# A change to a kernel

A Trainium2 kernel in raw Bass. Each change is traced through the code before it is run; then its result is given, and at the end why.

## The inputs

From the reference program:

~~~python
D_MODEL = 1024
BATCH = 1
SEQ = 512
DEPTH = 2
DEC_BATCH = 8
DEC_SEQ = 8
PAST_LEN = 4096
PAGE_SIZE = 128
N_MIXERS = 2
N_MLSTM = (DEPTH + 1) // 2
N_S5 = DEPTH // 2
M_HEADS = 8
QK_DIM = D_MODEL // 2
V_DIM = D_MODEL
DK = QK_DIM // M_HEADS
DV = V_DIM // M_HEADS
MLSTM_CHUNK = 64
IN_COLS = 2 * QK_DIM + 2 * V_DIM + 2 * M_HEADS
S5_GROUP = 16
S5_GROUPS = D_MODEL // S5_GROUP
S5_STATE = 64
DT_MIN = 0.001
DT_MAX = 0.1
D_FF = 4 * D_MODEL
EPS = 1e-6
kernel_name = "mlstm_s5_hybrid_decode_step"
~~~

The reference program's inputs, by name, type and shape:

~~~text
x_prompt: float32 [1, 512, 1024]
x_sample: float32 [8, 8, 1024]
state_mlstm_C: float32 [1, 8, 8, 64, 128]
state_mlstm_n: float32 [1, 8, 8, 64]
state_mlstm_m: float32 [1, 8, 8]
state_s5_re: float32 [1, 8, 64, 64]
state_s5_im: float32 [1, 8, 64, 64]
norm_mix_g: float32 [2, 1024]
norm_ffn_g: float32 [2, 1024]
norm_final_g: float32 [1024]
mlstm_w_in: float32 [1, 1024, 3088]
mlstm_b_i: float32 [1, 8]
mlstm_b_f: float32 [1, 8]
mlstm_head_norm_g: float32 [1, 1024]
mlstm_w_out: float32 [1, 1024, 1024]
s5_lambda_re: float32 [1, 64, 64]
s5_lambda_im: float32 [1, 64, 64]
s5_log_dt: float32 [1, 64]
s5_b_re: float32 [1, 64, 64, 16]
s5_b_im: float32 [1, 64, 64, 16]
s5_c_re: float32 [1, 64, 16, 64]
s5_c_im: float32 [1, 64, 16, 64]
s5_d: float32 [1, 1024]
s5_w_glu: float32 [1, 1024, 2048]
ffn_w_up: float32 [2, 1024, 4096]
ffn_w_down: float32 [2, 4096, 1024]
~~~

## The kernel

This version passes the check below. Parts that the changes do not touch are left out, as marked.

~~~python
from contextlib import ExitStack
import numpy as np
import concourse.bass as bass
from concourse import mybir
ALU = mybir.AluOpType
ACT = mybir.ActivationFunctionType
F32 = mybir.dt.float32
F32R = mybir.dt.float32r
P = 128
D = 1024
KT = D // P
B = 8
T = 8
TS = B * T
L = 512
N = TS + L
HN = N // 2
COLS = N // T
# ... lines 19 to 24 left out
FF = 4
G = 64
GC = 16
SP = 64
GP = G // 2
# ... lines 30 to 37 left out
I_FFN = (33, 113)
I_GLU = 97
HID0 = (8, 48)
N_SLABS = 177
V_MIX0, V_MIX1, V_FFN0, V_FFN1, V_FIN, V_HEAD, V_SKIP = range(7)
def build(nc, x_prompt, x_sample, st_C, st_n, st_m, st_re, st_im, g_mix, g_ffn, g_fin, w_in, b_i, b_f,
          g_head, w_out, lam_re, lam_im, log_dt, b_re, b_im, c_re, c_im, s5_d, w_glu, w_up, w_down,
          y_prompt, y_sample, p_C, p_n, p_m, p_re, p_im, s_C, s_n, s_m, s_re, s_im):
# ... lines 46 to 51 stand in the diff
    slab_up = [w_up[l].rearrange("(k p) c -> p k c", p=P) for l in range(2)]
    slab_down = [w_down[l].rearrange("(f k p) c -> p f k c", p=P, k=KT) for l in range(2)]
    ctx = ExitStack()
    with ctx:
        def sb(name, shape, dt=F32, stack=None):
            return (stack or ctx).enter_context(nc.sbuf_tensor(name, shape, dt))
# ... lines 58 to 62 left out
        acc = sb("acc", [P, N])
        sqb = sb("sqb", [P, N])
        ident = sb("ident", [P, P])
# ... lines 66 to 69 left out
        cT = sb("cT", [P, 2, GP, GC])
# ... lines 71 to 74 left out
        gs = sb("gs", [8, 32])
# ... lines 76 to 81 left out
        with ExitStack() as late_taps:
            late = sb("late", [P, 2, KT, N], stack=late_taps)
# ... lines 84 to 111 left out
        with ExitStack() as s5_mem:
            EC = sb("EC", [P, GP, SP], stack=s5_mem)
            ES = sb("ES", [P, GP, SP], stack=s5_mem)
            bb = sb("bb", [P, 2, GP, GC], stack=s5_mem)
            PW = sb("PW", [P, 3, T + 1, GP], stack=s5_mem)
            CA = sb("CA", [P, 2, GP, T + 1, GC], stack=s5_mem)
            CT = CA[:].rearrange("p r g j c -> p (r g j c)")
            srow = sb("srow", [P, 4, P], stack=s5_mem)
            prow = sb("prow", [2 * GP, P], stack=s5_mem)
            h0 = sb("h0", [P, 2, B, GP], stack=s5_mem)
            with ExitStack() as ffn_mem:
                rbuf = sb("rbuf", [P, N], stack=ffn_mem)
                tbuf = sb("tbuf", [P, N], stack=ffn_mem)
                qbuf = sb("qbuf", [P, N], stack=ffn_mem)
                braw = sb("braw", [P, 2, GP, GC], stack=ffn_mem)
                braw_row = braw[:, 1].rearrange("p g c -> p (g c)")
                dsel = braw_row[:, 96:112]
                dterm = braw[:, 0, 0:KT, :]
# ... lines 130 to 137 stand in the diff
                hP = sb("hP", [P, 2, GP], stack=s5_run)
                R2 = sb("R2", [P, COLS], stack=s5_run)
            with ExitStack() as glu_mem:
                gbuf = sb("gbuf", [P, N], stack=glu_mem)
                sbuf = sb("sbuf", [P, N], stack=glu_mem)
# ... lines 143 to 151 left out
        with ExitStack() as s5_a:
            U2 = sb("U2", [P, G, COLS], stack=s5_a)
            with ExitStack() as un_mem:
                unat = sb("unat", [P, KT, N], stack=un_mem)
            GT = sb("GT", [P, 2, 8, P], stack=s5_a)
            MT = sb("MT", [P, 2, 8, P], stack=s5_a)
            hN = sb("hN", [P, 2, B, GP], stack=s5_a)
# ... lines 159 to 165 stand in the diff
        with ExitStack() as fin_mem:
            xf = sb("xf", [P, KT, N], stack=fin_mem)
            ybuf = sb("ybuf", [P, NB, D], stack=fin_mem)
        finished = [ys] + [ybuf[:, i] for i in range(NB)]
        ps = ctx.enter_context(nc.psum_tensor("ps", [P, 8, 512], F32))
# ... lines 171 to 178 left out
        def sems(names):
            return [ctx.enter_context(nc.semaphore(n)) for n in names.split()]
        (x_in, vec_in, lam_in, craw_in, nrow_in, gate_in, b_in, st5_in) = sems(
            "x_in vec_in lam_in craw_in nrow_in gate_in b_in st5_in")
        (dve_step, act_step, pool_step) = sems(
            "dve_step act_step pool_step")
        (const_done, xt_done, x_ready, vec_pe, vec_ready, lam_pe, lam_act, lam_dve, craw_pe, craw_ready) = sems(
            "const_done xt_done x_ready vec_pe vec_ready lam_pe lam_act lam_dve craw_pe craw_ready")
        (whi_done, w_ready, slab_done) = sems(
            "whi_done w_ready slab_done")
        (sq_done, sq0_done, sq7_done, acc_done, xhi_done, xg_ready, stat_done, rms_done, R_ready) = sems(
            "sq_done sq0_done sq7_done acc_done xhi_done xg_ready stat_done rms_done R_ready")
        (scaled, squared, hhi_done, hid_ready) = sems(
            "scaled squared hhi_done hid_ready")
        (gate_pe, gate_act, am_ready, q4_clear, q4_ready, m_ready, dec_rhs, tk_pe, ex_ready) = sems(
            "gate_pe gate_act am_ready q4_clear q4_ready m_ready dec_rhs tk_pe ex_ready")
        (att_const, kv_done, kv_act, kv_dve, osig_act, osig_ready, us_done, us_arg, us_exp, es_ready) = sems(
            "att_const kv_done kv_act kv_dve osig_act osig_ready us_done us_arg us_exp es_ready")
        (u_done, s_done, exp_done, p_done, p_masked) = sems(
            "u_done s_done exp_done p_done p_masked")
        (qblk_ready, ncol_ready, pv_done, ot_act, ot_ready, ssq_done, ms_ready, rstd_ready, htok_ready,
         ht_done, hf_ready) = sems(
            "qblk_ready ncol_ready pv_done ot_act ot_ready ssq_done ms_ready rstd_ready htok_ready ht_done "
            "hf_ready")
        (kws_ready, upa_done, upb_done, cb_done, c_new, n_pe, n_rows) = sems(
            "kws_ready upa_done upb_done cb_done c_new n_pe n_rows")
        (bb_done, pool_pre, taps_done, kt_act, taps_set, taps_out, h0_act) = sems(
# ... lines 206 to 220 stand in the diff
            def link(self, ins):
                self.n += 1
                ins.then_inc(self.own, 1)
                self.eng.wait_ge(self.own, self.n)
        def load_slab(sp, base, j, src):
# ... lines 226 to 228 left out
            sp.dma_start(raw[:, s], src).then_inc(raw_in[s], 16)
        def split_hi(act, base, j):
# ... lines 231 to 233 left out
            act.wait_ge(raw_in[s], 16 * (base // 2 + 1) + 16 * j)
            nc.scalar.activation(whi[:, s], raw[:, s], ACT.Copy).then_inc(whi_done, 1)
        def split_lo(dve, base, j):
            s = base % 2
            dve.wait_ge(whi_done, base + 1 + 2 * j)
            nc.vector.tensor_tensor(wlo[:, s], raw[:, s], whi[:, s].bitcast(F32),
                                    ALU.subtract).then_inc(w_ready, 1)
        def product(pe, base, j, rhs, ready=None, ks=range(KT)):
            s = base % 2
            hi, lo = rhs
            if 0 in ks:
                pe.wait_ge(w_ready, base + 1 + 2 * j)
                if base >= 2:
                    pe.wait_ge(ps_free[s], base // 2 + j)
            for k in ks:
                if ready:
                    pe.wait_ge(ready[0], ready[1] + k + 1)
                for n, (w, a) in enumerate(((whi, hi), (whi, lo), (wlo, hi))):
                    for c in range(2):
                        last = nc.tensor.matmul(ps[:, 2 * s + c, 0:HN], w[:, s, k, :],
                                                a[:, k, c * HN:(c + 1) * HN],
                                                start=(k == 0 and n == 0), stop=(k == KT - 1 and n == 2))
            if KT - 1 in ks:
                last.then_inc(slab_done, 1)
# ... lines 258 to 276 left out
        def wait_x(eng, stage, q, j=0):
            if stage == 0:
                eng.wait_ge(x_ready, q + 1)
            else:
                base, step = X_SLABS[stage]
                base += step * q
                eng.wait_ge(ps_free[base % 2], base // 2 + 1 + step * j)
# ... lines 284 to 288 left out
        def prep_lo(dve, k, n, v):
            dve.wait_ge(xhi_done, KT * n + 1 + k)
            nc.vector.scalar_tensor_tensor(tile(xg_lo, k), tile(x, k), gain(v, k), tile(xg_hi, k).bitcast(F32),
                                           ALU.mult, ALU.subtract).then_inc(xg_ready, 1)
        sq0 = (sqb[:], qkvo[:, 23])
        ACC0 = (0, 8, 16, 23, 31, 38)
        def square_sums(pool, stage):
            n0 = ACC0[stage]
            if stage:
                wait_x(pool, stage, 0)
                nc.gpsimd.tensor_tensor(acc[:], x[:, 0], x[:, 0], ALU.mult).then_inc(acc_done, 1)
            for k in range(1, ACC0[stage + 1] - n0):
                pool.wait_ge(acc_done, n0 + k)
                if stage:
                    wait_x(pool, stage, k)
                    nc.gpsimd.tensor_tensor(sqb[:], x[:, k], x[:, k], ALU.mult).then_inc(sq_done, 1)
                    pool.wait_ge(sq_done, n0 - KT - (stage - 1) + k)
                    sq = sqb[:]
                else:
                    pool.wait_ge(sq0_done, k)
                    sq = sq0[k % 2]
                nc.gpsimd.tensor_tensor(acc[:], acc[:], sq, ALU.add).then_inc(acc_done, 1)
# ... lines 311 to 317 stand in the diff
        OFF = [0, 512, 1024, 896]
        block = ctx.enter_context(nc.Block())
        @block.sync
        def _(sp):
# ... lines 322 to 330 left out
            with nc.allow_non_contiguous_dma(reason="80 numbers"):
                sp.dma_start(gs[:, M0:M0 + B], st_m[0].rearrange("b h -> h b")).then_inc(gate_in, 16)
                sp.dma_start(gs[:, BI:BI + 1], b_i.rearrange("a h -> h a")).then_inc(gate_in, 16)
                sp.dma_start(gs[:, BF:BF + 1], b_f.rearrange("a h -> h a")).then_inc(gate_in, 16)
# ... lines 335 to 347 left out
            def load_state(h):
# ... lines 349 to 351 left out
                else:
                    sp.wait_ge(c_out[s], 16 * 3 * (h // 2))
                for b2 in range(2):
                    sp.dma_start(Cst[b2 * DK:(b2 + 1) * DK, s, :, 0:DV],
                                 st_C[0, b2::2, h].rearrange("b d e -> d b e")).then_inc(c_in[s], 16)
# ... lines 357 to 359 left out
            with nc.allow_non_contiguous_dma(reason="72 numbers"):
                sp.dma_start(s_m[0].rearrange("b h -> h b"), gs[:, MPT:MPT + B]).then_inc(out_done, 16)
                sp.dma_start(p_m[0].rearrange("b h -> h b"), gs[:, MPT + B:MPT + B + 1]).then_inc(out_done, 16)
            for h in range(H):
                s = h % 2
                sp.wait_ge(c_new, h + 1)
                for b2 in range(2):
                    sp.dma_start(s_C[0, b2::2, h].rearrange("b d e -> d b e"),
                                 Cst[b2 * DK:(b2 + 1) * DK, s, :, 0:DV]).then_inc(c_out[s], 16)
                sp.dma_start(p_C[0, 0, h], CP[:, s, :]).then_inc(c_out[s], 16)
# ... lines 370 to 378 left out
            def ffn_loads(l):
                up, down = I_FFN[l], I_FFN[l] + 8
# ... lines 381 to 395 left out
                with sp.Fori(0, 4) as j:
                    for q in range(2):
                        load_slab(sp, down + 48 + q, j, slab_down[l][:, FF - 1, :, bass.ds(q * P + j * (2 * P), P)])
            sp.wait_ge(out_done, 16 * 11)
            for s in range(2):
                sp.wait_ge(c_out[s], 16 * 3 * 4)
            for ri, a in enumerate((b_re, b_im)):
                for g2 in range(2):
                    sp.dma_start(braw[g2 * SP:(g2 + 1) * SP, ri],
                                 a[0].rearrange("(a b) p c -> b p a c", b=2)[g2]).then_inc(b_in, 16)
            for hf in range(2):
                for ri, a in enumerate((st_re, st_im)):
                    sp.dma_start(srow[:, 2 * ri + hf, :],
# ... lines 409 to 427 stand in the diff
                    sp.wait_ge(taps_set, 1)
                    sp.dma_start(d_taps.rearrange("(k p) c -> p k c", p=P), ktap[:]).then_inc(taps_out, 16)
            load_u(1)
            def load_taps(k):
                s = k % 2
                if 2 <= k < KT - 2:
                    sp.wait_ge(sy_done, k - 1)
                for i in range(T):
                    sp.dma_start(taps_of[k][i * GC:(i + 1) * GC],
                                 d_taps[k * P:(k + 1) * P, i * GC:i * GC + P].rearrange("(g c) m -> c g m", c=GC)).then_inc(mt_in[s] if k < KT - 2 else late_in[s], 16)
# ... lines 438 to 443 stand in the diff
            def fetch_y(n):
                sp.wait_ge(y2_out[n % 2], 16 * T * (n // 2 + 1))
                for k in groups[n]:
                    if k >= 2:
                        sp.wait_ge(gel_done, k - 1)
                    if k == 1:
                        sp.wait_ge(r2_pe, 1)
                    sp.dma_start(yn[k % 2], d_y[k * P:(k + 1) * P].rearrange("p t b -> p (t b)")).then_inc(yn_in[k % 2], 16)
            for n, group in enumerate(groups):
# ... lines 453 to 458 stand in the diff
                    sp.dma_start(d_y[first * P:(last + 1) * P].rearrange("(g c) t b -> t c g b", c=GC)[i],
                                 U2[i * GC:(i + 1) * GC, 8 * first:8 * last + 8, :]).then_inc(y2_out[n % 2], 16)
                fetch_y(n)
            for i in range(2):
                load_slab(sp, I_GLU + 2 + i, 0, slab_glu[:, :, P + D * (1 - i):2 * P + D * (1 - i)])
            sp.wait_ge(ssend_rows, 1)
            for hf in range(2):
                for ri, a in enumerate((s_re, s_im)):
                    sp.dma_start(a[0].rearrange("b (a g) p -> (b a) (g p)", g=2)[hf * P:(hf + 1) * P],
                                 srow[:, 2 * ri + hf, :]).then_inc(out_done, 16)
            for ri, a in enumerate((p_re, p_im)):
                sp.dma_start(a[0, 0].rearrange("(a g) p -> a (g p)", g=2), prow[ri * GP:(ri + 1) * GP, :]).then_inc(out_done, 16)
# ... lines 471 to 481 left out
            sp.wait_ge(c_out[0], 16 * 3 * 4)
            sp.wait_ge(c_out[1], 16 * 3 * 4)
        @block.gpsimd
        def _(pool):
# ... lines 486 to 517 left out
            for h in range(H):
                nc.gpsimd.tensor_scalar(qkvo[:, 16 + h], qkvo[:, 16 + h], 1.0, 0.5, ALU.add, ALU.mult).then_inc(osig_ready, 1)
# ... lines 520 to 527 left out
            def n_column(h):
                pool.wait_ge(c_in[h % 2], 32 * (h // 2 + 1))
# ... lines 530 to 532 left out
            nc.gpsimd.tensor_tensor(es, es, Msk[:].unsqueeze(1).to_broadcast([TS, H, TS]), ALU.mult).then_inc(es_ready, 1)
# ... lines 534 to 545 left out
            def keys(h):
# ... lines 547 to 554 left out
                nc.gpsimd.tensor_tensor(Kblk[:, s], Kws[0:TS, s, 0, :].unsqueeze(1).to_broadcast([TS, B, DK]),
                                        MB[:].unsqueeze(2).to_broadcast([TS, B, DK]), ALU.mult).then_inc(kws_ready, 1)
# ... lines 557 to 583 left out
            for s in range(2):
                pool.wait_ge(c_out[s], 16 * 3 * 4)
            pool.wait_ge(hid_ready, 8)
# ... lines 587 to 590 left out
            while n < SP:
                step = [t[:, :, n - 1:n].to_broadcast([P, GP, n]) for t in (EC, ES)]
                tmp = [CT[:, i * GP * 32:i * GP * 32 + GP * n].rearrange("p (g c) -> p g c", c=n) for i in range(2)]
# ... lines 594 to 599 left out
            for m in (1, 2, 4):
                step = [PW[:, i, m:m + 1, :].to_broadcast([P, m, GP]) for i in range(2)]
                tmp = [ptmp[:, i, 0:m * GP].rearrange("p (m g) -> p m g", m=m) for i in range(2)]
# ... lines 603 to 606 left out
            tmp = [ptmp[:, i, 0:GP * GC].rearrange("p (g c) -> p g c", g=GP) for i in range(2)]
# ... lines 608 to 610 left out
            own.link(nc.gpsimd.tensor_tensor(dsel, braw_row[:, 64:80], braw_row[:, 80:96], ALU.add))
            own.link(nc.gpsimd.tensor_tensor(dterm, dsel.unsqueeze(1).to_broadcast([P, KT, GC]),
                                             vec[:, V_SKIP, :].unsqueeze(2).to_broadcast([P, KT, GC]), ALU.mult))
            for k in range(KT):
                g = slice(4 * k, 4 * k + 4)
                c = [cT[:, ri, g, :].unsqueeze(2).to_broadcast([P, 4, T + 1, GC]) for ri in range(2)]
                a = [PW[:, v, :, g].rearrange("p j g -> p g j").unsqueeze(3).to_broadcast([P, 4, T + 1, GC]) for v in range(3)]
                tmp = [ptmp[:, i].rearrange("p (g j c) -> p g j c", g=4, c=GC) for i in range(2)]
                t = nc.gpsimd.tensor_tensor
                t(tmp[0], c[0], a[0], ALU.mult)
                own.link(t(tmp[1], c[1], a[1], ALU.mult))
                own.link(t(CA[:, 0, g], tmp[0], tmp[1], ALU.subtract))
# ... lines 623 to 628 stand in the diff
            for g2 in range(2):
                hf = slice(g2 * SP, (g2 + 1) * SP)
# ... lines 631 to 672 stand in the diff
                last = nc.gpsimd.tensor_tensor(hN[:, ri], hN[:, ri], tmp[2 + ri], ALU.add)
                if not ri:
                    own.link(last)
            last.then_inc(pool_pre, 1)
            pool.wait_ge(pool_pre, 1)
# ... lines 678 to 680 left out
        def _(act):
# ... lines 682 to 699 left out
            for k in range(KT):
                prep_hi(act, k, 0, 0, 0, V_MIX0)
                if k == 0:
                    nc.scalar.activation(acc[:], x[:, 0], ACT.Square).then_inc(acc_done, 1)
# ... lines 704 to 720 left out
            nc.scalar.activation(gs[:, DEC:DEC + B], gs[:, DEC:DEC + B], ACT.Exp).then_inc(gate_act, 1)
# ... lines 722 to 732 left out
            nc.scalar.activation(dcy[DK:P], ps[DK:P, 6, 0:64].rearrange("p (h b c) -> p h b c", h=H, c=2)[:, :, :, 1],
                                 ACT.Copy).then_inc(ex_ready, 1)
            act.wait_ge(ps_free[0], 12)
            act.wait_ge(ps_free[1], 11)
# ... lines 737 to 739 left out
            act.wait_ge(ps_free[1], 12)
            act.wait_ge(ps_free[0], 13)
            nc.scalar.activation(qkvo[:, 22:24, :], qkvo[:, 22:24, :], ACT.Tanh, scale=0.5).then_inc(osig_act, 1)
            for i in range(0, 12, 2):
                act.wait_ge(kv_done, i + 1)
                r = 2 * (i % 4)
                if i < 4:
                    nc.scalar.activation(Ktok[:, 1:5, i, :], ps[:, r, :].rearrange("p (i c) -> p i c", i=NB), ACT.Copy)
                    nc.scalar.activation(Ktok[0:TS, 0, i, :], ps[0:TS, r + 1, 0:P], ACT.Copy).then_inc(kv_act, 1)
                else:
                    nc.scalar.activation(Vtok[:, 1:5, i - 4, 0:DV], ps[:, r, :].rearrange("p (i c) -> p i c", i=NB), ACT.Copy)
                    nc.scalar.activation(Vtok[0:TS, 0, i - 4, 0:DV], ps[0:TS, r + 1, 0:P], ACT.Copy).then_inc(kv_act, 1)
# ... lines 752 to 760 left out
            def head_hi(h):
                act.wait_ge(hf_ready, h + 1)
                nc.scalar.activation(hid_hi[:, h], qkvo[:, 16 + h], ACT.Copy).then_inc(hhi_done, 1)
# ... lines 764 to 766 left out
            for h in range(H + 1):
# ... lines 768 to 776 left out
                if h < H:
# ... lines 778 to 782 left out
                    nc.scalar.activation(Is[:], ps[0:TS, 5, 2 * E1:3 * E1], ACT.Copy, scale=EX[0:TS, 0, 64 + h:65 + h]).then_inc(ot_act, 1)
# ... lines 784 to 787 left out
            nc.scalar.activation(TK[0:H, 1, 0:DK], ps[0:H, 7, 0:DK], ACT.Copy).then_inc(n_rows, 1)
            with act.Fori(0, 4) as j:
# ... lines 790 to 792 left out
            def up_act(base, j, e, n, first=False):
                s = base % 2
                act.wait_ge(slab_done, base + 1 + 2 * j)
                nc.scalar.activation(halves(rbuf[:]), slab_ps(s), ACT.Relu).then_inc(ps_free[s], 1)
                split_hi(act, base + 2, j)
                if first:
                    rms(act, 1 + n)
                act.wait_ge(scaled, 32 * n + 1 + e)
# ... lines 801 to 815 stand in the diff
                    up_act(base, j, e, l, first)
                    nc.scalar.activation(tile(hid_hi, k), qbuf[:], ACT.Copy).then_inc(hhi_done, 1)
                for e in range(2):
                    tile_up(up + e, 0, e, e, e == 0)
# ... lines 820 to 832 stand in the diff
                    act.wait_ge(taps_done, 1)
                    nc.scalar.activation(h0[:].rearrange("p r b g -> p (r b g)"), ps[:, 4, :], ACT.Copy).then_inc(h0_act, 1)
                    for r in range(2):
# ... lines 836 to 843 stand in the diff
                    for q in range(2):
                        split_hi(act, down + 50 + q, j)
            act.wait_ge(out_done, 16 * 11)
            for s in range(2):
                act.wait_ge(c_out[s], 16 * 3 * 4)
            ffn_act(0)
            def gelu(k):
                act.wait_ge(yn_in[k % 2], 16 * (k // 2 + 1))
                act.wait_ge(hid_ready, HID0[1] - KT + k)
                nc.scalar.activation(blocks(yv[:]), steps(yn[k % 2]), ACT.Gelu_apprx_tanh).then_inc(gel_done, 1)
                act.wait_ge(gel_done, k + 1)
                if k >= KT - 2:
                    act.wait_ge(sy_done, KT)
                nc.scalar.activation(hid_hi[:, k], yv[:], ACT.Copy).then_inc(hhi_done, 1)
# ... lines 858 to 865 stand in the diff
                    nc.scalar.activation(U2[:, 8 * k:8 * k + 8, :].rearrange("p (q a) b -> p a q b", a=2),
                                         ps[:, 6:8, 0:4 * COLS].rearrange("p a (q b) -> p a q b", q=4),
                                         ACT.Copy).then_inc(yev_ready, 1)
                for k in GELUS.get(i, ()):
                    gelu(k)
            act.wait_ge(ssend_pe, 1)
            nc.scalar.activation(srow[:].rearrange("p a b -> p (a b)"), ps[:, 4, :], ACT.Copy)
            nc.scalar.activation(prow[:], ps[0:2 * GP, 5, 0:P], ACT.Copy).then_inc(ssend_rows, 1)
            with act.Fori(0, 4) as j:
                for q in range(2):
# ... lines 876 to 878 left out
                    act.wait_ge(ps_free[0], I_GLU // 2 + 1 + q + 2 * j)
                    nc.scalar.activation(halves(gbuf[:]), slab_ps(1), ACT.Tanh, scale=0.5).then_inc(ps_free[1], 1)
# ... lines 881 to 890 left out
            for i in range(5):
                n = TS if i == 0 else P
                act.wait_ge(yt_done, i + 1)
                nc.scalar.activation(finished[i][:, 0:512], ps[0:n, YB[i], :], ACT.Copy, scale=fin[0:n, i:i + 1]).then_inc(y_act, 1)
        @block.vector
        def _(dve):
# ... lines 897 to 928 left out
            def scale_in(base, j, t):
                s = base % 2
                dve.wait_ge(slab_done, base + 1 + 2 * j)
                V.tensor_tensor(halves(tile(qkvo, t)), slab_ps(s), halves(R[:]), ALU.mult).then_inc(ps_free[s], 1)
# ... lines 933 to 974 left out
            V.tensor_tensor(gs[:, DEC:DEC + B], u[:, T - 1:TS:T], gs[:, M0:M0 + B], ALU.add).then_inc(m_ready, 1)
            V.tensor_copy(Q4[96:104, 0:TS], gw[:, GT1, 0:TS]).then_inc(q4_ready, 1)
            def c_columns(ri):
                dve.wait_ge(craw_pe, ri + 1)
                for g2 in range(2):
                    hf = slice(g2 * SP, (g2 + 1) * SP)
# ... lines 981 to 1020 left out
            V.tensor_tensor(gw[:, LF, 0:64].rearrange("k (h b) -> k h b", h=H),
                            ident[0:8, 0:8].unsqueeze(2).to_broadcast([8, H, B]),
                            gs[:, DEC:DEC + B].unsqueeze(1).to_broadcast([8, H, B]), ALU.mult).then_inc(dec_rhs, 1)
# ... lines 1024 to 1056 left out
            def states_b(h):
                dve.wait_ge(upb_done, h + 1)
                if h >= 2:
                    dve.wait_ge(c_out[h % 2], 16 * 3 * (h // 2))
# ... lines 1061 to 1070 left out
            def gated_lo(h):
                dve.wait_ge(hhi_done, h + 1)
                V.tensor_tensor(hid_lo[:, h], qkvo[:, 16 + h], hid_hi[:, h].bitcast(F32), ALU.subtract).then_inc(hid_ready, 1)
            dve.wait_ge(us_done, 1)
            V.tensor_tensor(Es.rearrange("s (h t) -> s h t", h=H), ps[0:TS, 7, :].rearrange("s (h t) -> s h t", h=H),
                            TK[0:TS, 0, 0:H].unsqueeze(2).to_broadcast([TS, H, TS]), ALU.add).then_inc(us_arg, 1)
# ... lines 1077 to 1080 left out
            def head_norm(h):
# ... lines 1082 to 1087 left out
                V.tensor_scalar(st5[:, 4, :], st5[:, 3, :], 1.0 / DV, EPS, ALU.mult, ALU.add).then_inc(ms_ready, 1)
# ... lines 1089 to 1093 left out
            for h in range(H + 1):
# ... lines 1095 to 1104 left out
                if h < H:
                    dve.wait_ge(ot_act, h + 1)
                    V.tensor_tensor(OT[0:TS, 0, :], ps[0:TS, 5, E1:2 * E1], Is[:], ALU.add).then_inc(ot_ready, 1)
# ... lines 1108 to 1110 left out
            def add_down(base, j, m):
                s = base % 2
                dve.wait_ge(slab_done, base + 1 + 2 * j)
                V.tensor_tensor(halves(tile(x, m)), halves(tile(x, m)), slab_ps(s), ALU.add).then_inc(ps_free[s], 1)
# ... lines 1115 to 1119 left out
            def ffn_dve(l):
                up, down = I_FFN[l], I_FFN[l] + 8
                def tile_up(base, j, e, k, first=False):
                    s = base % 2
                    if first:
                        split_lo(dve, base + 2, j)
                        inv_rms(dve, 1 + l)
                    dve.wait_ge(ps_free[s], base // 2 + 1 + j)
                    V.tensor_tensor(tbuf[:], rbuf[:], R[:], ALU.mult).then_inc(scaled, 1)
                    if not first:
                        split_lo(dve, base + 2, j)
                    dve.wait_ge(hhi_done, HID0[l] + 1 + e)
                    V.tensor_tensor(tile(hid_lo, k), qbuf[:], tile(hid_hi, k).bitcast(F32),
                                    ALU.subtract).then_inc(hid_ready, 1)
# ... lines 1134 to 1173 left out
            def states(k):
# ... lines 1175 to 1179 left out
                dve.wait_ge(v_done, k + 1)
# ... lines 1181 to 1184 left out
                if k == 0:
                    dve.wait_ge(u_out, 16 * KT)
                own.link(V.tensor_copy(hN[:, :, :, g].rearrange("p r b g -> p r g b"), v0))
                V.tensor_tensor(rot[:, 0], rot[:, 0], rot[:, 1], ALU.add)
                V.tensor_tensor(rot[:, 2], rot[:, 2], rot[:, 3], ALU.subtract).then_inc(h_ready, 1)
                dve.wait_ge(h_ready, k + 1)
# ... lines 1191 to 1197 left out
                if k >= 2:
                    dve.wait_ge(sy_done, k - 1)
# ... lines 1200 to 1202 left out
                V.tensor_copy(hP[:, :, g], Hst[:, s, :, :, COLS]).then_inc(hst_ready, 1)
            def gelu_lo(k):
                dve.wait_ge(hhi_done, HID0[1] - KT + 1 + k)
                V.tensor_tensor(hid_lo[:, k], yv[:], hid_hi[:, k].bitcast(F32), ALU.subtract).then_inc(hid_ready, 1)
            dve.wait_ge(s5_set, 1)
# ... lines 1208 to 1214 left out
            with dve.Fori(0, 4) as j:
                for q in range(2):
                    base = I_GLU + 2 * q
                    split_lo(dve, base + 2, 2 * j)
                    dve.wait_ge(ps_free[1], base // 2 + 1 + 2 * j)
                    V.tensor_scalar(sbuf[:], gbuf[:], 1.0, 0.5, ALU.add, ALU.mult).then_inc(sig_done, 1)
# ... lines 1221 to 1226 left out
                    V.tensor_tensor(tile(x, k), tile(x, k), tb2[:], ALU.add).then_inc(ps_free[0], 1)
# ... lines 1228 to 1239 left out
        def _(pe):
            pe.wait_ge(const_done, 1)
            pe.wait_ge(vec_in, 16 * 5)
            nc.tensor.transpose(ps[:, 4, 0:56], vrow[:], ident[0:56, 0:56]).then_inc(vec_pe, 1)
            pe.wait_ge(nrow_in, 16 * 8)
            nc.tensor.transpose(ps[:, 7, 0:32], nrow[:], ident[0:32, 0:32]).then_inc(vec_pe, 1)
            pe.wait_ge(x_in, 16 * 5)
            for k in range(KT):
# ... lines 1248 to 1252 left out
                nc.tensor.transpose(ps[:, r + 1, 0:TS], xtok[0:TS, 0, k * P:(k + 1) * P],
                                    ident[0:TS, 0:TS]).then_inc(xt_done, 1)
            pe.wait_ge(x_ready, KT - 1)
            pe.wait_ge(const_done, 2)
            xg, hid = (xg_hi, xg_lo), (hid_hi, hid_lo)
# ... lines 1258 to 1301 left out
            pe.wait_ge(ps_free[0], 13)
            pe.wait_ge(ps_free[1], 12)
            pe.wait_ge(ex_ready, 2)
            for i in range(12):
# ... lines 1306 to 1313 left out
                nc.tensor.transpose(ps[0:TS, r + 1, 0:P], qkvo[:, 4 + i, 0:TS], ident[:]).then_inc(kv_done, 1)
# ... lines 1315 to 1331 left out
            def heads_out(h):
# ... lines 1333 to 1338 left out
                nc.tensor.transpose(ps[:, 7, 448:512], Htok[0:TS, 0, :], ident[0:TS, 0:TS]).then_inc(ht_done, 1)
# ... lines 1340 to 1403 left out
            nc.tensor.transpose(ps[0:H, 7, 0:DK], nP[:], ident[0:DK, 0:DK]).then_inc(n_pe, 1)
            for i in range(2):
                product(pe, I_OUT + i, 0, hid, (hid_ready, 0), (KT - 1,))
            with pe.Fori(0, 3) as j:
                for q in range(2):
                    product(pe, 27 + q, j, hid)
            def taps():
                pe.wait_ge(bb_done, 1)
                for k in range(KT):
                    for q in range(4):
                        g = 4 * k + q
                        for ri in range(2):
                            last = nc.tensor.matmul(ps[32 * q:32 * q + 32, 6 + k // 4, k % 4 * P:(k % 4 + 1) * P],
                                                    bblk[:, ri, g].rearrange("p a c -> p (a c)"),
                                                    CA[:, ri, g, 0:T, :].rearrange("p j c -> p (j c)"),
                                                    start=(ri == 0), stop=(ri == 1))
                pe.wait_ge(st5_in, 64)
# ... lines 1421 to 1435 stand in the diff
                product(pe, up, 0, xg, (xg_ready, KT * (1 + l)))
                stats(pe, 1 + 2 * l)
                product(pe, up + 1, 0, xg)
# ... lines 1439 to 1464 stand in the diff
                for q in range(4):
# ... lines 1466 to 1472 stand in the diff
                s = k % 2
                pe.wait_ge(hst_ready, k + 1)
                if k < KT - 2:
                    pe.wait_ge(mt_in[s], 16 * T * (k // 2 + 1))
                else:
                    pe.wait_ge(late_in[s], 16 * T)
                if k:
                    pe.wait_ge(yev_ready, k)
                for q in range(4):
                    o = [ps[:, 6 + g2, q * COLS:(q + 1) * COLS] for g2 in range(2)]
                    for g2 in range(2):
                        nc.tensor.matmul(o[g2], taps_of[k][:, 2 * q + g2, :], U2[:, 8 * k + 2 * q + g2, :], start=True, stop=False)
                    for ri in range(2):
                        for g2 in range(2):
                            st = slice(g2 * SP, (g2 + 1) * SP)
                            last = nc.tensor.matmul(o[g2], CA[st, ri, 4 * k + q, 1:T + 1, :].rearrange("p j c -> p (j c)"),
                                                    Hst[st, s, ri, q, 0:COLS], start=False, stop=(ri == 1))
                last.then_inc(sy_done, 1)
            pe.wait_ge(ps_free[0], I_GLU // 2 + 1)
            pe.wait_ge(ps_free[1], I_GLU // 2)
# ... lines 1493 to 1511 stand in the diff
                    answers(i - 1)
            pe.wait_ge(pool_pre, 1)
            for i in range(4):
                nc.tensor.transpose(ps[:, 4, i * P:(i + 1) * P], hN[:, i // 2].rearrange("p b g -> p (b g)")[:, i % 2 * P:(i % 2 + 1) * P], ident[:])
            nc.tensor.transpose(ps[0:2 * GP, 5, 0:P], hP[:].rearrange("p r g -> p (r g)"), ident[:]).then_inc(ssend_pe, 1)
            for ks in (range(KT - 1), (KT - 1,)):
                for i in range(2):
                    product(pe, I_GLU + i, 0, hid, (hid_ready, HID0[1] - KT), ks)
            with pe.Fori(0, 7) as j:
                for q in range(2):
                    product(pe, I_GLU + 2 + q, j, hid)
# ... lines 1523 to 1526 left out
            for c in range(0, N, 64):
                hf, i = (0, 0) if c == 0 else ((c - TS) // 64 % 2, 1 + (c - TS) // P)
# ... lines 1529 to 1533 left out
            pe.wait_ge(ps_free[0], N_SLABS // 2 + 1)
            pe.wait_ge(ps_free[1], N_SLABS // 2)
# ... lines 1536 to 1564 left out
~~~

## The check

Each version is built for the chip and then run in the instruction-level simulator with its race detector on. The run must end, and the outputs must be finite and agree with the reference within bounds. A version can fail by a data race, a semaphore race, a deadlock, NaN or inf, wrong values, a read of memory that it has not written, or a refusal by the build. The simulator fills memory that was never written with NaN and refuses most reads of bytes that still belong to an earlier tile.

## Change 1, to the kernel above

~~~diff
--- before.py
+++ after.py
@@ -46,6 +46,7 @@
     d_taps = nc.dram_tensor("d_taps", (D, TAPS), F32, kind="Internal").ap()
     d_u = nc.dram_tensor("d_u", (D, T, COLS), F32, kind="Internal").ap()
     d_y = nc.dram_tensor("d_y", (D, T, COLS), F32, kind="Internal").ap()
+    d_gain = nc.dram_tensor("d_gain", (KT, 2, P, 4 * P), F32, kind="Internal").ap()
     slab_in = w_in[0].rearrange("(k p) c -> p k c", p=P)
     slab_out = w_out[0].rearrange("(k p) c -> p k c", p=P)
     slab_glu = w_glu[0].rearrange("(k p) c -> p k c", p=P)
@@ -130,8 +131,6 @@
                 ptmp = sb("ptmp", [P, 2, N], stack=ffn_mem)
             rowsel = ptmp[:, 0, 0:11 * GC]
             with ExitStack() as s5_run:
-                GS = sb("GS", [P, 2, 4, T * GC], stack=s5_run)
-                gtmp = sb("gtmp", [P, 4, T * GC], stack=s5_run)
                 rot = sb("rot", [P, 4, 4, SP], stack=s5_run)
                 rho = sb("rho", [P, 4, SP], stack=s5_run)
                 Hst = sb("Hst", [P, 2, 2, 4, COLS + 1], stack=s5_run)
@@ -159,7 +158,14 @@
         yn, yv = (sqb[:], R[:]), acc
         taps_of = [MT[:, k % 2] for k in range(KT - 2)] + [
             late[:, i, KT - 2:KT].rearrange("p a n -> p (a n)")[:, 0:8 * P].rearrange("p (g m) -> p g m", g=8) for i in range(2)]
-        gains_by = (GS[:], cT[:].rearrange("p r (q j) c -> p r q (j c)", q=4))
+        gains_by = (ptmp[:].rearrange("p r n -> p (r n)")[:, 0:2 * 4 * P].rearrange("p (r q c) -> p r q c", r=2, q=4),
+                    cT[:].rearrange("p r (q j) c -> p r q (j c)", q=4))
+        gtmp = braw_row.rearrange("p (q c) -> p q c", q=4)
+        staged = (acc[:, 0:4 * P], sqb[:, 0:4 * P])
+        GT_LATE = {2: (0, 2), 3: (1, 2), 4: (0, 4), 5: (1, 4)}
+        gains_of = [GT[:, k % 2] if k not in GT_LATE else
+                    late[:, GT_LATE[k][0], GT_LATE[k][1]:GT_LATE[k][1] + 2].rearrange("p a n -> p (a n)")[:, 0:8 * P]
+                    .rearrange("p (g m) -> p g m", g=8) for k in range(KT)]
         with ExitStack() as taps_mem:
             bblk = sb("bblk", [P, 2, GP, 2, GC], stack=taps_mem)
             ktap = sb("ktap", [P, KT, TAPS], stack=taps_mem)
@@ -206,15 +212,16 @@
             "bb_done pool_pre taps_done kt_act taps_set taps_out h0_act")
         (u_ready, u_out, row_sel, r2_pe, r2_act, r2_ready, un_ready) = sems(
             "u_ready u_out row_sel r2_pe r2_act r2_ready un_ready")
-        (s5_set, gs_ready, gt_done, gt_ready, v_done, h_ready, hst_ready, sy_done, yev_ready, gel_done) = sems(
-            "s5_set gs_ready gt_done gt_ready v_done h_ready hst_ready sy_done yev_ready gel_done")
+        (s5_set, gs_ready, gt_done, gt_staged, gt_out, v_done, h_ready, hst_ready, sy_done, yev_ready, gel_done) = sems(
+            "s5_set gs_ready gt_done gt_staged gt_out v_done h_ready hst_ready sy_done yev_ready gel_done")
         (ssend_pe, ssend_rows, sig_done, glu_done) = sems(
             "ssend_pe ssend_rows sig_done glu_done")
         (fin_pe, fin_act, fin_ready, xf_ready, yt_done, y_act, y_dve, y_out, out_done) = sems(
             "fin_pe fin_act fin_ready xf_ready yt_done y_act y_dve y_out out_done")
-        raw_in, ps_free, c_in, c_out, u2_in, mt_in, late_in, yn_in, y2_out = (
+        raw_in, ps_free, c_in, c_out, u2_in, mt_in, late_in, yn_in, y2_out, gt_in = (
             [ctx.enter_context(nc.semaphore(f"{n}{s}")) for s in range(2)]
-            for n in ("raw_in", "ps_free", "c_in", "c_out", "u2_in", "mt_in", "late_in", "yn_in", "y2_out"))
+            for n in ("raw_in", "ps_free", "c_in", "c_out", "u2_in", "mt_in", "late_in", "yn_in", "y2_out", "gt_in"))
+        gt_late = {k: ctx.enter_context(nc.semaphore(f"gt_late{k}")) for k in GT_LATE}
         class Steps:
             def __init__(self, eng, own):
                 self.eng, self.own, self.n = eng, own, 0
@@ -311,7 +318,6 @@
         def last_squares(dve, stage):
             wait_x(dve, stage, KT - 1)
             nc.vector.tensor_tensor(R[:], x[:, KT - 1], x[:, KT - 1], ALU.mult).then_inc(sq7_done, 1)
-        GB = (6, 2, 0, 2, 0, 2, 0, 2)
         GELUS = {4: (0,), 5: (1,), 6: (2,), 7: (3, 4), 8: (5,), 9: (6,), 10: (7,)}
         GELU_LOS = {4: (0,), 5: (1,), 7: (2, 3, 4), 8: (5,), 9: (6,), 10: (7,)}
         YB = (0, 2, 6, 0, 2)
@@ -409,19 +415,33 @@
                                  a[0].rearrange("b (a g) p -> (b a) (g p)", g=2)[hf * P:(hf + 1) * P]).then_inc(st5_in, 16)
             ffn_loads(0)
             def load_u(half):
-                sp.wait_ge(u_out, 16 * 4 * (half + 1))
+                sp.wait_ge(u_out, 16 * (KT if half else 5))
                 g = slice(half * G // 2, (half + 1) * G // 2)
                 for i in range(T):
                     sp.dma_start(U2[i * GC:(i + 1) * GC, g, :],
                                  d_u.rearrange("(g c) t b -> t c g b", c=GC)[T - 1 - i, :, g]).then_inc(u2_in[half], 16)
+            def load_gains(k):
+                if k in GT_LATE:
+                    landed = gt_late[k]
+                else:
+                    landed = gt_in[k % 2]
+                    if k < 2:
+                        sp.wait_ge(u_out, 16 * 5)
+                        sp.wait_ge(gt_out, 16 * 2 * KT)
+                    else:
+                        sp.wait_ge(v_done, k - 5)
+                sp.dma_start(gains_of[k].rearrange("p (r q) c -> p r (q c)", r=2),
+                             d_gain[k].rearrange("r p c -> p r c")).then_inc(landed, 16)
             for k in range(KT):
                 if k < 6:
                     load_slab(sp, I_FFN[0] + 58 + k, 0, slab_down[0][:, FF - 1, :, (k + 2) * P:(k + 3) * P])
                 else:
                     load_slab(sp, I_GLU + k - 6, 0, slab_glu[:, :, D * (7 - k):D * (7 - k) + P])
-                if k == 4:
+                if k == 5:
                     sp.wait_ge(taps_out, 16)
                     load_u(0)
+                    load_gains(0)
+                    load_gains(1)
                 sp.wait_ge(u_ready, k + 1)
                 sp.dma_start(d_u[k * P:(k + 1) * P].rearrange("p t b -> p (t b)"), unat[:, k]).then_inc(u_out, 16)
                 if k == 3:
@@ -438,6 +458,8 @@
             load_taps(0)
             load_taps(1)
             sp.wait_ge(slab_done, I_GLU)
+            for k in GT_LATE:
+                load_gains(k)
             load_taps(KT - 2)
             load_taps(KT - 1)
             groups = ((0, 1), (2, 3), (4,), (5,), (6,), (7,))
@@ -453,6 +475,9 @@
                 for k in group:
                     if k + 2 < KT - 2:
                         load_taps(k + 2)
+                if n == 0:
+                    load_gains(6)
+                    load_gains(7)
                 first, last = group[0], group[-1]
                 sp.wait_ge(yev_ready, last + 1)
                 for i in range(T):
@@ -623,6 +648,27 @@
                 t(tmp[0], c[0], a[2], ALU.mult)
                 own.link(t(tmp[1], c[1], a[0], ALU.mult))
                 own.link(t(CA[:, 1, g], tmp[0], tmp[1], ALU.subtract))
+            def gains(k):
+                g = slice(4 * k, 4 * k + 4)
+                v = [bb[:, ri, g, :].unsqueeze(2).to_broadcast([P, 4, T, GC]) for ri in range(2)]
+                a = [PW[:, ri, 0:T, g].rearrange("p j g -> p g j").unsqueeze(3).to_broadcast([P, 4, T, GC]) for ri in range(2)]
+                gs = gains_by[k % 2]
+                re, im, tmp = (t.rearrange("p g (j c) -> p g j c", c=GC) for t in (gs[:, 0], gs[:, 1], gtmp))
+                t = nc.gpsimd.tensor_tensor
+                if k:
+                    pool.wait_ge(gs_ready, k)
+                    pool.wait_ge(gt_staged, 2 * k)
+                    pool.wait_ge(gt_out, 16 * 2 * k)
+                if k >= 2:
+                    pool.wait_ge(gt_done, k - 1)
+                t(re, v[0], a[0], ALU.mult)
+                own.link(t(tmp, v[1], a[1], ALU.mult))
+                own.link(t(re, re, tmp, ALU.subtract))
+                t(im, v[0], a[1], ALU.mult)
+                own.link(t(tmp, v[1], a[0], ALU.mult))
+                t(im, im, tmp, ALU.add).then_inc(gs_ready, 1)
+            for k in range(KT):
+                gains(k)
             pool.wait_ge(slab_done, I_FFN[0] + 56)
             own.link(nc.gpsimd.memset(bblk[:], 0.0))
             own.link(nc.gpsimd.memset(ktap[:, :, 0:PAD], 0.0))
@@ -631,42 +677,20 @@
                 last = nc.gpsimd.tensor_copy(bblk[hf, :, :, g2, :], bb[hf])
             last.then_inc(bb_done, 1)
             pool.wait_ge(bb_done, 1)
-            def gains(k):
-                g = slice(4 * k, 4 * k + 4)
-                v = [bb[:, ri, g, :].unsqueeze(2).to_broadcast([P, 4, T, GC]) for ri in range(2)]
-                a = [PW[:, ri, 0:T, g].rearrange("p j g -> p g j").unsqueeze(3).to_broadcast([P, 4, T, GC]) for ri in range(2)]
-                gs = gains_by[k % 2]
-                re, im, tmp = (t.rearrange("p g (j c) -> p g j c", c=GC) for t in (gs[:, 0], gs[:, 1], gtmp[:]))
-                t = nc.gpsimd.tensor_tensor
-                if k:
-                    pool.wait_ge(gs_ready, k)
-                if k >= 2:
-                    pool.wait_ge(gt_done, k - 1)
-                t(re, v[0], a[0], ALU.mult)
-                own.link(t(tmp, v[1], a[1], ALU.mult))
-                own.link(t(re, re, tmp, ALU.subtract))
-                t(im, v[0], a[1], ALU.mult)
-                own.link(t(tmp, v[1], a[0], ALU.mult))
-                t(im, im, tmp, ALU.add).then_inc(gs_ready, 1)
-            pool.wait_ge(hid_ready, HID0[0] + 32)
-            gains(0)
             pool.wait_ge(kt_act, 2)
             own_tap = ktap[:, :, PAD:PAD + GC]
             nc.gpsimd.tensor_tensor(own_tap, own_tap, dterm, ALU.add).then_inc(taps_set, 1)
-            gains(1)
+            pool.wait_ge(gt_done, KT)
             own.link(nc.gpsimd.memset(rowsel, 0.0))
             nc.gpsimd.memset(rowsel[:, 7 * GC:8 * GC], 1.0).then_inc(row_sel, 1)
+            pool.wait_ge(gt_out, 16 * 2 * KT)
             square_sums(pool, 2)
             pool.wait_ge(r2_pe, 1)
             own.link(nc.gpsimd.memset(Hst[:, :, :, :, B:B + 1], 0.0))
             nc.gpsimd.memset(rho[:], 0.0).then_inc(s5_set, 1)
-            for k in range(2, KT):
-                gains(k)
             pool.wait_ge(h_ready, KT)
-            pool.wait_ge(gt_done, KT)
-            pool.wait_ge(gs_ready, KT)
             a8 = [PW[:, ri, T:T + 1, :].to_broadcast([P, B, GP]) for ri in range(2)]
-            tmp = [GS[:, i // 2, 2 * (i % 2):2 * (i % 2) + 2, :].rearrange("p a b -> p (a b)").rearrange("p (b g) -> p b g", b=B)
+            tmp = [cT[:].rearrange("p r g c -> p (r g c)")[:, i * B * GP:(i + 1) * B * GP].rearrange("p (b g) -> p b g", b=B)
                    for i in range(4)]
             cmul(tmp[2], tmp[3], a8, (h0[:, 0], h0[:, 1]), tmp)
             for ri in range(2):
@@ -801,15 +825,13 @@
                 nc.scalar.activation(qbuf[:], tbuf[:], ACT.Square).then_inc(squared, 1)
                 act.wait_ge(squared, 32 * n + 1 + e)
                 return nc.scalar.activation
-            def gains_out(k):
-                s = k % 2
-                act.wait_ge(gt_done, k + 1)
-                if k >= 2:
-                    act.wait_ge(v_done, k - 1)
-                elif k == 0:
-                    act.wait_ge(u_out, 16 * 4)
-                nc.scalar.activation(GT[:, s].rearrange("p (r q) c -> p r (q c)", r=2), ps[:, GB[k]:GB[k] + 2, :],
-                                     ACT.Copy).then_inc(gt_ready, 1)
+            def gains_out(k, i):
+                act.wait_ge(gt_done, k + 1 + 2 * i)
+                for ri in range(2):
+                    nc.scalar.activation(staged[ri], ps[:, 6 + ri, :], ACT.Copy).then_inc(gt_staged, 1)
+                act.wait_ge(gt_staged, 2 * k + 2 + 4 * i)
+                for ri in range(2):
+                    act.dma_start(d_gain[bass.ds(k + 2 * i, 1), ri].rearrange("k p c -> p (k c)"), staged[ri]).then_inc(gt_out, 16)
             def ffn_act(l):
                 up, down = I_FFN[l], I_FFN[l] + 8
                 def tile_up(base, j, e, k, first=False):
@@ -820,13 +842,24 @@
                 with act.Fori(1, 4) as j:
                     for q in range(2):
                         tile_up(up + q, j, q + 2 * j, q + 2 * j)
-                with act.Fori(0, FF - 1) as f:
+                def middle(f):
                     with act.Fori(0, 4) as j:
                         for q in range(2):
                             split_hi(act, down + 2 + q, 8 * f + j)
-                    with act.Fori(0, 4) as j:
-                        for q in range(2):
-                            tile_up(up + 16 + q, 8 * f + j, 8 + q + 8 * f + 2 * j, q + 2 * j)
+                if l == 0:
+                    for f in range(FF - 1):
+                        middle(f)
+                        with act.Fori(0, 2) as i:
+                            for q in range(4):
+                                tile_up(up + 16 + 16 * f + q, 2 * i, 8 + 8 * f + q + 4 * i, q + 4 * i)
+                                if f and q % 2:
+                                    gains_out(4 * (f - 1) + q // 2, i)
+                else:
+                    with act.Fori(0, FF - 1) as f:
+                        middle(f)
+                        with act.Fori(0, 4) as j:
+                            for q in range(2):
+                                tile_up(up + 16 + q, 8 * f + j, 8 + q + 8 * f + 2 * j, q + 2 * j)
                 if l == 0:
                     for q in range(3):
                         split_hi(act, down + 50 + q, 0)
@@ -836,8 +869,6 @@
                         nc.scalar.activation(ktap[:, 4 * r:4 * r + 4, PAD:TAPS], ps[:, 6 + r, :].rearrange("p (k c) -> p k c", k=4),
                                              ACT.Copy).then_inc(kt_act, 1)
                     for q in range(3, KT):
-                        if q == 6:
-                            gains_out(0)
                         split_hi(act, down + 50 + q, 0)
                     return
                 with act.Fori(0, 3) as j:
@@ -858,8 +889,6 @@
             act.wait_ge(r2_pe, 1)
             nc.scalar.activation(R2[:], ps[:, 6, 0:COLS], ACT.Sqrt, bias=eps[:, 0:1], scale=1.0 / D).then_inc(r2_act, 1)
             for i in range(KT + 3):
-                if i + 1 < KT:
-                    gains_out(i + 1)
                 if 0 <= i - 1 < KT:
                     k = i - 1
                     act.wait_ge(sy_done, k + 1)
@@ -1421,15 +1450,11 @@
                 for i in range(4):
                     last = nc.tensor.transpose(ps[:, 4, i * P:(i + 1) * P], srow[:, i, :], ident[:])
                 last.then_inc(taps_done, 1)
-            def gains_turn(k):
-                pe.wait_ge(gs_ready, k + 1)
-                if k == 0:
-                    pe.wait_ge(kt_act, 2)
-                elif k >= 3:
-                    pe.wait_ge(gt_ready, k - 1)
+            def gains_turn(k, i):
+                pe.wait_ge(gs_ready, k + 1 + 2 * i)
                 for ri in range(2):
                     for q in range(4):
-                        last = nc.tensor.transpose(ps[:, GB[k] + ri, q * P:(q + 1) * P], gains_by[k % 2][:, ri, q, :], ident[:])
+                        last = nc.tensor.transpose(ps[:, 6 + ri, q * P:(q + 1) * P], gains_by[k % 2][:, ri, q, :], ident[:])
                 last.then_inc(gt_done, 1)
             def ffn_pe(l):
                 up, down = I_FFN[l], I_FFN[l] + 8
@@ -1439,26 +1464,37 @@
                 with pe.Fori(0, 3) as j:
                     for q in range(2):
                         product(pe, up + 2 + q, j, xg)
-                with pe.Fori(0, FF - 1) as f:
+                def middle(f):
                     product(pe, down, 8 * f, hid, (hid_ready, HID0[l] + 8 * f))
                     product(pe, down + 1, 8 * f, hid)
                     with pe.Fori(0, 3) as j:
                         for q in range(2):
                             product(pe, down + 2 + q, 8 * f + j, hid)
-                    with pe.Fori(0, 4) as j:
-                        for q in range(2):
-                            product(pe, up + 16 + q, 8 * f + j, xg)
+                if l == 0:
+                    for f in range(FF - 1):
+                        middle(f)
+                        with pe.Fori(0, 2) as i:
+                            for q in range(4):
+                                product(pe, up + 16 + 16 * f + q, 2 * i, xg)
+                                if f and q % 2:
+                                    gains_turn(4 * (f - 1) + q // 2, i)
+                else:
+                    with pe.Fori(0, FF - 1) as f:
+                        middle(f)
+                        with pe.Fori(0, 4) as j:
+                            for q in range(2):
+                                product(pe, up + 16 + q, 8 * f + j, xg)
                 product(pe, down + 48, 0, hid, (hid_ready, HID0[l] + 24))
                 for i in range(1, KT):
                     if l == 0 and i == 3:
                         taps()
-                    if l == 0 and i == 4:
-                        gains_turn(0)
                     product(pe, down + 48 + i, 0, hid)
             ffn_pe(0)
             def block_sums(k):
-                s = k % 2
-                pe.wait_ge(gt_ready, k + 1)
+                if k in GT_LATE:
+                    pe.wait_ge(gt_late[k], 16)
+                else:
+                    pe.wait_ge(gt_in[k % 2], 16 * (1 + (k > 1)))
                 if k:
                     pe.wait_ge(h_ready, k)
                 pe.wait_ge(un_ready, k + 1)
@@ -1466,7 +1502,7 @@
                     for g2 in range(2):
                         hf = slice(g2 * SP, (g2 + 1) * SP)
                         for ri in range(2):
-                            last = nc.tensor.matmul(ps[hf, 4 + ri, q * COLS:(q + 1) * COLS], GT[:, s, 4 * ri + q, hf],
+                            last = nc.tensor.matmul(ps[hf, 4 + ri, q * COLS:(q + 1) * COLS], gains_of[k][:, 4 * ri + q, hf],
                                                     U2[:, 8 * k + 2 * q + g2, :], start=True, stop=True)
                 last.then_inc(v_done, 1)
             def answers(k):
@@ -1493,19 +1529,15 @@
             pe.wait_ge(acc_done, ACC0[3])
             pe.wait_ge(sq7_done, 1)
             pe.wait_ge(row_sel, 1)
-            pe.wait_ge(gt_ready, 1)
             for i in range(T):
                 hf, c = slice(i // 4 * 64, i // 4 * 64 + 64), (7 - i % 4) * GC
                 for a in (acc, R):
                     last = nc.tensor.matmul(ps[hf, 6, 0:COLS], rowsel[:, c:c + 64], a[:, T - 1 - i::T],
                                             start=(i % 4 == 0 and a is acc), stop=(i % 4 == 3 and a is R))
             last.then_inc(r2_pe, 1)
-            gains_turn(1)
             pe.wait_ge(h0_act, 1)
             pe.wait_ge(r2_act, 1)
             for i in range(KT + 1):
-                if 0 < i < KT - 1:
-                    gains_turn(i + 1)
                 if i < KT:
                     block_sums(i)
                 if i:
~~~

### Trace

1. The hunks in order.
 - DRAM `d_gain` (KT,2,P,512) is added.
 - SBUF `GS` and `gtmp` are removed from `s5_run`. `gains_by` becomes (ptmp view, cT view), `gtmp` a view of `braw_row`, `staged` halves of acc and sqb, and `gains_of` uses GT or `late` tiles.
 - Semaphore `gt_ready` goes. `gt_staged`, `gt_out`, `gt_in[2]` and `gt_late{2,3,4,5}` come. `GB` goes.
 - SP: `load_u` thresholds change, `load_gains` is added, and the load point moves from k == 4 to k == 5.
 - Pool: gains(0..7) move before the `bblk` memset, and new waits precede `rowsel` and `square_sums`.
 - ACT and PE: the FFN 0 middle loop is unrolled, with gains in banks 6 and 7. `block_sums` waits on DMA semaphores.

2. Sizes. `ptmp` is [P,2,576], 1152 floats, and the view takes 2·4·128 = 1024. `cT` is 2·32·16 = 1024 floats; with q=4, j = 8, giving [P,2,4,128]. `braw_row` is 32·16 = 512 = 4·128. `acc[:,0:512]` fits in 576. A `late` pair of tiles is 1152 floats, with 1024 used. SBUF shrinks by 4 KiB + 2 KiB per partition, so no space question arises, unless the stacks overlap differently. `s5_run` sits inside `ffn_mem` after `ptmp`; `rot`, `rho`, `Hst`, `hP` and `R2` move down 6 KiB. `glu_mem` begins after `s5_run` closes, at the same base. Sizes close.

3. Pool gains timing. Is `braw_row` free for `gtmp`? `dsel` is in `braw_row[:,96:112]`, and `dterm` is in `braw[:,0]`, the other half. `dsel` is read by the `dterm` product, which is `own.link`ed, so it is complete. `dterm` in half 0 survives for `own_tap`. `braw_row[:,64:96]` was read for `dsel`, linked. This closes.

4. Pool `ptmp` in gains(0): the CA loop's tmp (ptmp) last reads are `own.link`ed, so they are complete. `cT` in gains(1): its last CA reads are `t(tmp[0], c[0], a[2])`, unlinked, then a linked `tmp[1]`. The following subtract is linked and reads `tmp[0]`, so by queue order and the link they finished. Other readers of cT: `c_columns` on DVE wrote it before `craw_ready`. PE does not read cT before gains(1) writes it. It closes.

5. gains(k) on Pool: `gs_ready` ≥ k, `gt_staged` ≥ 2k, `gt_out` ≥ 32k. So gains(1) starts only after ACT staged gains 0 and the DMA landed. From k = 2 on, writes into slot k % 2 need `gt_done` ≥ k−1; gains k−2 is transposed. Pool runs one ahead only: gains(k) after gains(k−1) has left.
 - PE order is f=1: i=0 q=1 → gains 0, q=3 → 1; i=1 → 2, 3. For f=2, `4*(f-1)+q//2` is 4, 5, then 6, 7. `gs_ready` ≥ k+1+2i: for i=0, k=0 gives 1, k=1 gives 2; for i=1 it gives 3 and 4. Good.
 - ACT: `gt_done` ≥ k+1+2i agrees; `gt_staged` ≥ 2k+2+4i is 2 per gain. d_gain index k+2i agrees.

6. Can this deadlock? gains_turn(1) on PE waits for gains(1) on Pool, which needs `gt_out` 32 from ACT's `gains_out(0)`. ACT reaches that after `tile_up` q=1, which needs `slab_done` of product q=1, issued before `gains_turn(0)`. PE then runs q=2 and q=3, and `gains_turn(1)` waits on Pool while ACT proceeds. ACT's tile_up includes `split_hi(base+2, j)`, needing SP slab loads, which are throttled by slab consumption. Does anything gate Pool? Pool's earlier waits (`hid_ready` 8, then CA) precede f=1. No cycle is seen.

7. Slab numbers in the unrolled loop. The original is base `up+16+q`, j' = 8f+j. `up_act` waits `slab_done` ≥ base+1+2j'. The unrolled form has base `up+16+16f+q`, q in 0..3, and `2*i`: up+16+16f+q+4i+1. The original is up+16+q+16f+2j+1 with 2j+q = 0..7; q+4i covers the same. `ps_free` ≥ base//2+j agrees: up = 33 is odd, and (33+16+16f+q)//2+2i is 24+8f, 25+8f, 25+8f, 26+8f for q = 0..3; the original at q=2 is j=1, q=0, (49)//2+8f+1 = 25+8f. Agrees. The parity s is preserved. e is `8 + 8f + q + 4i`, destination k is q+4i. Agrees. DVE keeps its own loop and SP its own.

8. PSUM banks 6 and 7 in FFN 0. Products use banks 0–3 and `stats` elsewhere. Banks 6 and 7 are free by then: attention's reads ended before FFN 0. PE's gains_turn(k+1) overwrites banks 6 and 7 after `gs_ready` k+2, which follows `gt_staged` 2(k+1), so ACT has read them. taps() then writes banks 6 and 7 after i == 3: it waits `bb_done`, and Pool's `bb_done` follows all of gains(7), which waits only for gains 6 staged. Is gain 7's ACT read of banks 6 and 7 ordered before taps()? PE taps wait `bb_done`, then Pool's `pool.wait_ge(slab_done, I_FFN[0] + 56)`: slab 88 = 33+56−1 belongs to the last pre-`down+48` slab. Between them, `product(pe, down+48..50)` precede taps. down = 41, so down+48 = 89. `product(down+48)` needs `hid_ready` HID0+32, so all f=2 hidden tiles. The last, tile 31, has q=3, i=1; `gains_out` follows that tile_up on ACT. Next, ACT runs `split_hi(act, down + 50 + q, 0)` for q in 0..2, in order after `gains_out(7)`'s copies. Slab down+50's product waits `w_ready`, which needs `split_lo`, which waits `whi_done` from that split, which ACT issues after its staging copies; ACT also stalls at `act.wait_ge(gt_staged, ...)` before that. So product down+50 (i=2) comes after. taps() is at i == 3, after i=2. Closed by that chain.

9. `staged` uses acc and sqb. acc at FFN 0: `square_sums` stage 1 (FFN 0 norm) on Pool is done and read by `stats` on PE before product up+1. sqb the same, since Pool's adds precede. ACT writes staged at f=1 after `gt_done`, after PE's stats in order; PE reads complete with later `slab_done`. ACT restaging: gains_out(k+1) waits `gt_done` k+2, which implies `gs_ready` k+2, which implies `gt_out` 32(k+1). Closed. `square_sums(pool, 2)` writes acc after `gt_out` 256. `yn` = sqb is loaded by SP later, after `r2_pe`; fetch k=0 comes after `y2_out`. Closed.

10. `gt_out` counting: two DMAs of 16 each gain, and the waits always ask the whole total outstanding. Only two are in flight when the threshold is 32k, so the sum is full only when both have landed. Closed.

11. `late` tiles at GT_LATE: (0,2..3), (1,2..3), (0,4..5), (1,4..5); taps use (i,6..7). These lie under hid_hi/hid_lo or xg, in the `late` stack, whose aliases are left out; the load follows `sp.wait_ge(slab_done, I_GLU)`, the end of FFN 0's products, as for the taps. If `late` aliases the hid buffers, gelu writes `hid_hi[:, k]` early: `gelu(k)` for k < 6 occurs at i ≥ 4, and `if k >= KT - 2: act.wait_ge(sy_done, KT)` guards just tiles 6, 7 of hid. Gelu tile 2 at i = 5 needs `late` half 0 tile 2 (gain 2) finished: GELUS[5] = (1,), [6] = (2,), and gelu(2) at ACT i=6 follows `sy_done` ≥ 6, after block_sums(2). gelu(3), gelu(4) at i=7 follow `sy_done` 7, hence block_sums(4) and (5). gelu(5) at 8. gelu_lo follow `hhi_done`. Safe under that mapping.

12. DMA into GT: load_gains(0), (1) wait `u_out` 80. GT was allocated in `s5_a` after `unat` closed, so GT aliases `unat`. `unat` holds 8·576 floats; GT is 2·1024 floats, MT next 2048, total 4096 of 4608. GT covers floats 0–2047, that is unat tiles 0..3 (2304). `u_out` 80 counts 5 DMAs (k=0..4). The highest tile under GT is therefore tile 3, whose store is among the five, and all five have been issued by k == 5, so 80 is exact. `load_u(0)` with 80 covers tiles 0–3, and `load_u(1)` waits 128. Both close.

13. Later loads: load_gains(6) waits `v_done` 1 and load_gains(7) waits 2, so GT slots 0 and 1 have been read. `block_sums` asks `gt_in` 16 then 32, with one DMA outstanding per slot. SP issues them after load_taps(3), which needs `sy_done` 2; answers(1) precedes block_sums(6) on PE, so there is no cycle. The SP wait `gt_out` 256 precedes every d_gain read. Closed.

14. Pool's tail. `rowsel` in ptmp follows `gt_done` KT, so gains 6 has been transposed. The final tmp in cT takes 4·256 = 1024 floats, after gains 7 was transposed. The r2 matmul in bank 6 follows `row_sel`, which follows `kt_act` 2. h0 is ordered by `h0_act`, then `v_done`, then `h_ready`. `bblk` and `ktap` now follow the gains, and gains read neither.

15. The new operands: Pool touches SBUF only, ACT reads PSUM as fp32, and `act.dma_start` runs between SBUF and DRAM. The dynamic slice has a size-1 k folded into c, contiguous per partition. One new DRAM slice per trip, no overlap.

16. Weighing. The riskiest access is taps() overwriting banks 6 and 7 after gains 7. It is closed by `split_hi(act, down + 50 + q, 0)` coming after `gains_out` on ACT, with product down+50 before taps(). Left-out aliases of `late` remain a small doubt. The forecast is a pass.

Verdict before the run: it passes the check (chance of passing: 80 in 100).

### Result

The version passed the check.

## Why change 1 passed

A near version failed with a semaphore race:

~~~text
SemaphoreRace: PE (I-7900) waits for semaphore $237 gt_late0 >= 16, which can be met by SP (I-387) (incremented it to 16) and also by SP (I-389) (incremented it to 32): on hardware the wait may pass after either.
~~~

From that version to this one:

~~~diff
--- before.py
+++ after.py
@@ -219,7 +219,8 @@
         (fin_pe, fin_act, fin_ready, xf_ready, yt_done, y_act, y_dve, y_out, out_done) = sems(
             "fin_pe fin_act fin_ready xf_ready yt_done y_act y_dve y_out out_done")
-        raw_in, ps_free, c_in, c_out, u2_in, mt_in, late_in, yn_in, y2_out, gt_in, gt_late = (
+        raw_in, ps_free, c_in, c_out, u2_in, mt_in, late_in, yn_in, y2_out, gt_in = (
             [ctx.enter_context(nc.semaphore(f"{n}{s}")) for s in range(2)]
-            for n in ("raw_in", "ps_free", "c_in", "c_out", "u2_in", "mt_in", "late_in", "yn_in", "y2_out", "gt_in", "gt_late"))
+            for n in ("raw_in", "ps_free", "c_in", "c_out", "u2_in", "mt_in", "late_in", "yn_in", "y2_out", "gt_in"))
+        gt_late = {k: ctx.enter_context(nc.semaphore(f"gt_late{k}")) for k in GT_LATE}
         class Steps:
             def __init__(self, eng, own):
@@ -415,5 +416,5 @@
             ffn_loads(0)
             def load_u(half):
-                sp.wait_ge(u_out, 16 * 4 * (half + 1))
+                sp.wait_ge(u_out, 16 * (KT if half else 5))
                 g = slice(half * G // 2, (half + 1) * G // 2)
                 for i in range(T):
@@ -422,9 +423,9 @@
             def load_gains(k):
                 if k in GT_LATE:
-                    landed = gt_late[k % 2]
+                    landed = gt_late[k]
                 else:
                     landed = gt_in[k % 2]
                     if k < 2:
-                        sp.wait_ge(u_out, 16 * 4)
+                        sp.wait_ge(u_out, 16 * 5)
                         sp.wait_ge(gt_out, 16 * 2 * KT)
                     else:
@@ -1492,5 +1493,5 @@
             def block_sums(k):
                 if k in GT_LATE:
-                    pe.wait_ge(gt_late[k % 2], 16 * (k // 2))
+                    pe.wait_ge(gt_late[k], 16)
                 else:
                     pe.wait_ge(gt_in[k % 2], 16 * (1 + (k > 1)))
~~~

The easiest break was the set of four late gain loads. `for k in GT_LATE:` followed by `load_gains(k)` issues k = 2, 3, 4, 5 with no wait between them, so all four may be in flight together. In the near version `landed = gt_late[k % 2]` put k = 2 and 4 on one semaphore, and PE waited for `16 * (k // 2)`, that is 16 for k = 2. The message names this: `gt_late0 >= 16` can be met by the SP increment to 16 and by the one to 32.

The deciding rule is in the message. The DMA page adds that engines finish independently, so sixteen parts drawn from two loads can reach 16 before the first has landed. `gt_late = {k: ...}` gives each load its own semaphore, and `pe.wait_ge(gt_late[k], 16)` asks for its whole total.

The near version also waited for 64 on `u_out` at k == 5, when five stores, 80 in all, had been issued. By the same rule 64, taken by itself, without the wait for `taps_out` before it, can be met with the store of one of tiles 0 to 3 unfinished. The message does not name this. `16 * 5`, and `16 * (KT if half else 5)`, ask for everything issued.

On a chip. No chip run of this version is shown, and a pass in the simulator leaves that open.

The trace in hindsight. The forecast was right. Steps 10, 12 and 13 carry it for the counters: each DMA wait asks for all that is in flight, 80 for `u_out` and 256 for `gt_out`. The late loads' own semaphores, where the near version broke, were listed in step 1 but never tested.

Step 2 is false in "`s5_run` sits inside `ffn_mem` after `ptmp`". By the indentation `ffn_mem` has closed, so the two share a base. For the same reason "SBUF shrinks by 4 KiB + 2 KiB per partition" is false: `s5_run` falls from 4120 floats to 2584, but `ffn_mem` still takes 3904 from that base, so the peak there falls by at most 216 floats, 864 bytes. `Hst` now takes floats 1280 to 2448, over part of `qbuf` and `braw`. Pool's memset of it follows `gt_done` KT and `r2_pe`, so the uses of `gtmp` and `dterm` are over.

Step 8's "`stats` elsewhere" and step 11's layout of `late` rest on left-out lines; the pass shows only that neither hid a fault in the simulator. Step 11's "Gelu tile 2 at i = 5" is false: `GELUS` puts `gelu(2)` at i = 6, as the same step then says. Step 1's "halves of acc and sqb" is loose: `staged` takes 512 of the 576 columns of each.

To carry over. When several DMAs are issued without a wait between them, the safe form is that each has its own semaphore or that every wait asks for the total of all increments that may have been issued before it passes, save those ordered after the increments that it counts. When a load point moves past another issue, as from k == 4 to k == 5, recount that total.
